# A change to a kernel

A Trainium2 kernel in Tile. Each change is traced through the code before it is run; then its result is given, and at the end why.

## The inputs

From the reference program:

~~~python
D_MODEL = 1024
BATCH = 1
SEQ = 1024
DEPTH = 1
HEAD_DIM = 64
DIL_GROUPS = ((128, 1), (512, 4), (2048, 16))
N_DIL_GROUPS = 3
A_HEADS_PER_GROUP = 4
A_HEADS = N_DIL_GROUPS * A_HEADS_PER_GROUP
A_WIDTH = A_HEADS * HEAD_DIM
A_OUT = A_HEADS_PER_GROUP * HEAD_DIM
SB_HEADS = 8
SB_WIDTH = SB_HEADS * HEAD_DIM
BLOCK = 128
ROPE_THETA = 10000.0
MEM_LEN = 256
X_HEADS = 4
X_HEAD_DIM = 128
X_WIDTH = X_HEADS * X_HEAD_DIM
D_FF = ((8 * D_MODEL // 3 + 127) // 128) * 128
CONV_WIDTH = 3
EPS = 1e-6
IN_COLS = 3 * A_WIDTH + 3 * SB_WIDTH + 2 * D_MODEL
kernel_name = "hybrid_dilated_stickbreak_gated_block"
_drawn_inputs = setup_inputs
def setup_inputs(seed: int = 0) -> dict:
    key = jax.random.key(seed)
    ks = jax.random.split(key, 20)
    f32 = jnp.float32
    def w(k, shape, fan_in):
        return jax.random.normal(k, shape, f32) * (fan_in ** -0.5)
    def gain(k, shape):
        return 1.0 + 0.02 * jax.random.normal(k, shape, f32)
    L = DEPTH
    return {
        "x": jax.random.normal(ks[0], (BATCH, SEQ, D_MODEL), f32),
        "mem": jax.random.normal(ks[1], (BATCH, MEM_LEN, D_MODEL), f32),
        "ln_mix_g": gain(ks[2], (L, D_MODEL)),
        "w_in": w(ks[3], (L, D_MODEL, IN_COLS), D_MODEL),
        "b_gate": 0.02 * jax.random.normal(ks[4], (L, 2 * D_MODEL), f32),
        "w_branch_a": w(ks[5], (L, A_OUT, D_MODEL), A_OUT),
        "w_branch_b": w(ks[6], (L, SB_WIDTH, D_MODEL), SB_WIDTH),
        "w_out": w(ks[7], (L, D_MODEL, D_MODEL), D_MODEL),
        "ln_x_g": gain(ks[8], (L, D_MODEL)),
        "ln_mem_g": gain(ks[9], (L, D_MODEL)),
        "w_xq": w(ks[10], (L, D_MODEL, X_WIDTH), D_MODEL),
        "w_xkv": w(ks[11], (L, D_MODEL, 2 * X_WIDTH), D_MODEL),
        "w_xo": w(ks[12], (L, X_WIDTH, D_MODEL), X_WIDTH),
        "ln_ffn_g": gain(ks[13], (L, D_MODEL)),
        "w_up": w(ks[14], (L, D_MODEL, 2 * D_FF), D_MODEL),
        "conv_w": w(ks[15], (L, CONV_WIDTH, 2 * D_FF), CONV_WIDTH),
        "conv_b": 0.02 * jax.random.normal(ks[16], (L, 2 * D_FF), f32),
        "w_down": w(ks[17], (L, D_FF, D_MODEL), D_FF),
        "ln_f_g": gain(ks[18], (D_MODEL,)),
    }
def setup_inputs(seed=0):
    import zlib
    import numpy as np
    out = dict(_drawn_inputs(seed))
    spreads = {}
    factors = {'ln_mix_g': 5.767,
     'b_gate': 8.0,
     'ln_x_g': 8.0,
     'ln_mem_g': 8.0,
     'ln_ffn_g': 3.783,
     'conv_b': 3.973,
     'ln_f_g': 2.902}
    for name, (base, spread) in spreads.items():
        noise = np.random.default_rng([zlib.crc32(name.encode()), seed]).standard_normal(out[name].shape)
        drawn = base * np.exp(spread * noise) if base else spread * noise
        out[name] = __import__('jax').numpy.asarray(drawn.astype(out[name].dtype))
    for name, factor in factors.items():
        out[name] = (out[name] * factor).astype(out[name].dtype)
    return out
~~~

## The kernel

This version passes the check below.

~~~python
from contextlib import ExitStack
import concourse.bass as bass
import concourse.tile as tile
from concourse import mybir
from concourse._compat import with_exitstack
F32 = mybir.dt.float32
F32R = mybir.dt.float32r
AF = mybir.ActivationFunctionType
ALU = mybir.AluOpType
PSUM = bass.MemoryType.PSUM
DRAM = bass.MemoryType.DRAM
P = 128
T = 1024
D = 1024
NK = D // P
HT = 512
MEM = 256
EPS = 1e-6
NEG = -1.0e30
DIL = (1, 4, 16)
NA = 6
NS = 4
DFF = 2816
NF = DFF // P
OW = 132
NST = 11
NOST = 5
GATES = (0, 0, 0, 0, 0, 0, 1, 1, 1)
TAIL_MIX = 4
V_MIX, V_X, V_MEM, V_FFN, V_BG, V_CB, V_CW, V_N = 0, 8, 16, 24, 32, 48, 92, 224
@with_exitstack
def hybrid_layer(ctx: ExitStack, tc: tile.TileContext, x, xT, mem, memT, w_in, w_br, w_out, w_xq, w_xk, w_xv, w_xo, w_up,
                 w_down, vecs, ln_f, consts, tabs, out):
    nc = tc.nc
    cp = ctx.enter_context(tc.tile_pool(name="cp", bufs=1))
    dp = ctx.enter_context(tc.tile_pool(name="dp", bufs=1, space=DRAM))
    bp = ctx.enter_context(tc.tile_pool(name="bp", bufs=1))
    pp = ctx.enter_context(tc.tile_pool(name="pp", bufs=1, space=PSUM))
    ident = cp.tile([P, P], F32, name="ident")
    vec = cp.tile([P, V_N], F32, name="vec")
    neghalf = cp.tile([P, 8], F32, name="neghalf")
    ga_d = dp.tile([16, P, T], F32, name="ga_d")
    yt_d = dp.tile([6, P, T], F32, name="yt_d")
    o_d = dp.tile([T, NA * OW], F32, name="o_d")
    rs_d = dp.tile([T], F32, name="rs_d")
    def f(ap):
        return ap.bitcast(F32)
    def raw_w(dram, n=1024):
        raw = bp.tile([P, n], F32, tag="wr", name="wr", bufs=3)
        nc.sync.dma_start(raw, dram)
        return raw
    def split(raw):
        n = raw.shape[1]
        hi = bp.tile([P, n], F32R, tag="wh", name="wh", bufs=4)
        lo = bp.tile([P, n], F32R, tag="wl", name="wl", bufs=4)
        nc.scalar.activation(hi, raw, AF.Copy)
        nc.vector.tensor_tensor(lo, raw, f(hi), op=ALU.subtract)
        return hi, lo
    def wchunks(dram, n=1024, raw=None):
        raw = raw_w(dram, n) if raw is None else raw
        for c in range(0, n, 512):
            yield (c // P, ) + split(raw[:, c:min(n, c + 512)])
    def act2():
        hi = bp.tile([P, NK, HT], F32R, tag="a2h", name="a2h", bufs=2)
        lo = bp.tile([P, NK, HT], F32R, tag="a2l", name="a2l", bufs=2)
        return hi, lo
    def mm3(ps, wl, rl, first, last):
        (wh, wo), (rh, ro) = wl, rl
        nc.tensor.matmul(ps, wh, rh, start=first, stop=False)
        nc.tensor.matmul(ps, wh, ro, start=False, stop=False)
        nc.tensor.matmul(ps, wo, rh, start=False, stop=last)
    def hilo(hi, lo, ps, scale=None):
        if scale is None:
            nc.scalar.activation(hi, ps, AF.Copy)
            nc.vector.tensor_tensor(lo, ps, f(hi), op=ALU.subtract)
        else:
            nc.scalar.activation(hi, ps, AF.Copy, scale=scale)
            nc.vector.scalar_tensor_tensor(lo, ps, scale, f(hi), op0=ALU.mult, op1=ALU.subtract)
    def rstd(ss, n=1):
        nc.gpsimd.tensor_tensor(ss, ss, neghalf[:, :n], op=ALU.pow)
    def transpose_gain(xns, dst, gain):
        n = len(xns)
        for k in range(NK):
            tp = pp.tile([P, 512], F32, tag="tr", name="trg", bufs=2)
            for i, xn in enumerate(xns):
                nc.tensor.transpose(tp[:, i * P:(i + 1) * P], xn[:, k * P:(k + 1) * P], ident)
            hi, lo = dst(k)
            hilo(hi, lo, tp[:, :n * P], vec[:, gain + k:gain + k + 1])
    def row_bcast(cols, n):
        tp = pp.tile([P, 512], F32, tag="tr", name="trr", bufs=2)
        for i in range(n):
            nc.tensor.transpose(tp[:, i * P:(i + 1) * P], cols[:, i:i + 1].to_broadcast([P, P]), ident)
        return tp
    sa = ExitStack()
    ap = sa.enter_context(tc.tile_pool(name="ap", bufs=1, side="right"))
    nc.vector.memset(neghalf, -0.5)
    cst = ap.tile([P, 512], F32, name="cst")
    band = cst[:, 0:256]
    bdiag = cst[:, 256:384]
    strict = cst[:, 384:512]
    nT = [act2(), act2()]
    J0 = (0, 6, 12)
    nc.sync.dma_start(vec, vecs)
    raw0 = [raw_w(w_in[J0[0]])]
    ws0 = []
    for k in range(NK):
        xt = ap.tile([P, T], F32, tag="xs", name="xt", bufs=4)
        nc.sync.dma_start(xt, xT[k])
        if k < 2:
            raw0.append(raw_w(w_in[J0[k + 1]]))
        for h in range(2):
            hilo(nT[h][0][:, k], nT[h][1][:, k], xt[:, h * HT:(h + 1) * HT], vec[:, V_MIX + k:V_MIX + k + 1])
    nc.sync.dma_start(ident, consts[:, 0:P])
    nc.sync.dma_start(cst, consts[:, P:])
    rs8 = ap.tile([P, 8], F32, name="rs8")
    for t in range(8):
        xk = ap.tile([P, D], F32, tag="kg", name="xk", bufs=4)
        nc.sync.dma_start(xk, x[t * P:(t + 1) * P, :])
        nc.scalar.activation(xk, xk, AF.Square, accum_out=rs8[:, t:t + 1])
    nc.vector.tensor_scalar(rs8, rs8, 1.0 / D, EPS, op0=ALU.mult, op1=ALU.add)
    rstd(rs8, 8)
    rbc = ap.tile([P, T], F32, name="rbc")
    for q in range(2):
        nc.vector.tensor_copy(rbc[:, q * HT:(q + 1) * HT], row_bcast(rs8[:, 4 * q:4 * q + 4], 4))
    zsc = ap.tile([P, 2, 8], F32, name="zsc")
    nc.vector.tensor_scalar(zsc[:, 0], rs8, 0.125, None, op0=ALU.mult)
    nc.vector.tensor_scalar(zsc[:, 1], rs8, -0.125, None, op0=ALU.mult)
    nc.gpsimd.dma_start(rs_d.rearrange("(t p) -> p t", p=P), rs8)
    rs_p1 = ap.tile([P, 8], F32, name="rs_p1")
    rs_p2 = ap.tile([P, 8], F32, name="rs_p2")
    for r in range(4):
        nc.gpsimd.dma_start(rs_p1[:, 2 * r:2 * r + 2], rs_d.rearrange("(c p r) -> r p c", c=2, r=4)[r])
    for e in range(2):
        nc.gpsimd.dma_start(rs_p2[e * 64:(e + 1) * 64], rs_d.rearrange("(l b e) -> e l b", b=8, e=2)[e])
    rs_perm = {1: rs8, 4: rs_p1, 16: rs_p2}
    def project(j):
        ps = [pp.tile([P, HT], F32, tag="mm", name="mm", bufs=3) for _ in range(2)]
        for k0, wh, wl in wchunks(w_in[j]):
            for h in range(2):
                for kk in range(4):
                    k, ks = k0 + kk, slice(kk * P, (kk + 1) * P)
                    mm3(ps[h], (wh[:, ks], wl[:, ks]), (nT[h][0][:, k], nT[h][1][:, k]), k == 0, k == NK - 1)
        return ps
    def project_first():
        bank = lambda tag, bufs: pp.tile([P, HT], F32, tag=tag, name="mm0", bufs=bufs)
        ps = [[bank("mm", 3), bank("mm", 3)], [bank("mm", 3), bank("av", 1)], [bank("zz", 2), bank("zz", 2)]]
        for c in range(2):
            ws = [split(raw0[j][:, c * 512:(c + 1) * 512]) for j in range(3)]
            for kk in range(4):
                k, ks = 4 * c + kk, slice(kk * P, (kk + 1) * P)
                for j in range(3):
                    for h in range(2):
                        mm3(ps[j][h], (ws[j][0][:, ks], ws[j][1][:, ks]), (nT[h][0][:, k], nT[h][1][:, k]), k == 0,
                            k == NK - 1)
        return dict(zip(J0, ps))
    ready = project_first()
    def projected(j):
        return ready.pop(j) if j in ready else project(j)
    def evac_rstd(j):
        ps = projected(j)
        xs = ap.tile([P, T], F32, tag="xs", name="xr", bufs=4)
        for h in range(2):
            hs = slice(h * HT, (h + 1) * HT)
            nc.vector.tensor_tensor(xs[:, hs], ps[h], rbc[:, hs], op=ALU.mult)
        return xs
    def gate(j):
        nc.gpsimd.dma_start(ga_d[j], evac_rstd(30 + j))
    def evac_perm(j, dil):
        ps = projected(j)
        xs = ap.tile([P, T], F32, tag="xs", name="xs", bufs=4)
        n = HT // dil
        for h in range(2):
            if dil == 1:
                nc.scalar.activation(xs[:, h * HT:(h + 1) * HT], ps[h], AF.Copy)
            else:
                nc.scalar.activation(xs.rearrange("p (r l) -> p r l", r=dil)[:, :, h * n:(h + 1) * n],
                                     ps[h].rearrange("p (l r) -> p r l", r=dil), AF.Copy)
        return xs
    def q_stacks(src):
        qa = ap.tile([P, T], F32R, tag="st", name="qa", bufs=NST)
        qb = ap.tile([P, T], F32R, tag="st", name="qb", bufs=NST)
        nc.scalar.activation(qa[0:64], src[0:64], AF.Copy)
        nc.scalar.activation(qb[64:128], src[64:128], AF.Copy)
        nc.vector.tensor_tensor(qa[64:128], src[0:64], f(qa[0:64]), op=ALU.subtract)
        nc.vector.tensor_tensor(qb[0:64], src[64:128], f(qb[64:128]), op=ALU.subtract)
        return qa, qb
    def k_stacks(src):
        res = []
        for lo, hi in ((0, 64), (64, 128)):
            kh = ap.tile([P, T], F32R, tag="st", name="kh", bufs=NST)
            kl = ap.tile([P, T], F32R, tag="st", name="kl", bufs=NST)
            a, b = slice(lo, hi), slice(64 - lo, 128 - lo)
            nc.scalar.activation(kh[a], src[a], AF.Copy)
            nc.vector.tensor_tensor(kl[a], src[a], f(kh[a]), op=ALU.subtract)
            nc.gpsimd.dma_start(kh[b], kh[a])
            nc.gpsimd.dma_start(kl[b], kl[a])
            res.append((kh, kl))
        return res
    def v_tokens(xs, rs):
        v = ap.tile([P, 8, P], F32, tag="v", name="v", bufs=2)
        for q in range(2):
            tp = pp.tile([P, 512], F32, tag="tr", name="trv", bufs=2)
            for i in range(4):
                nc.tensor.transpose(tp[:, i * P:(i + 1) * P], xs[:, (4 * q + i) * P:(4 * q + i + 1) * P], ident)
            nc.vector.tensor_tensor(v[:, 4 * q:4 * q + 4, :], tp.rearrange("p (a b) -> p a b", a=4),
                                    rs[:, 4 * q:4 * q + 4].unsqueeze(2).to_broadcast([P, 4, P]), op=ALU.mult)
        return v
    tab = {}
    def rope(xs, g):
        if g not in tab:
            c = ap.tile([P, T], F32, tag="cos", name="cos")
            s = ap.tile([P, T], F32, tag="sin", name="sin")
            nc.sync.dma_start(c, tabs[g, 0])
            nc.sync.dma_start(s, tabs[g, 1])
            rp = rbc.rearrange("p (l r) -> p r l", r=DIL[g])
            for tb in (c, s):
                tv = tb.rearrange("p (r l) -> p r l", r=DIL[g])
                nc.vector.tensor_tensor(tv, tv, rp, op=ALU.mult)
            tab[g] = (c, s)
        c, s = tab[g]
        xw = ap.tile([P, T], F32, tag="xs", name="xw", bufs=4)
        for b in range(4):
            o = (b ^ 1) * 32
            nc.gpsimd.dma_start(xw[b * 32:(b + 1) * 32], xs[o:o + 32])
        nc.vector.tensor_tensor(xs, xs, c, op=ALU.mult)
        nc.gpsimd.tensor_tensor(xw, xw, s, op=ALU.mult)
        nc.vector.tensor_tensor(xs, xs, xw, op=ALU.add)
        return xs
    pairs = {}
    def proj_pair(p):
        st = pairs[p] = {}
        dil = DIL[p // 2] if p < NA else 1
        jq, jk, jv = (p, 6 + p, 12 + p) if p < NA else (18 + p - NA, 22 + p - NA, 26 + p - NA)
        def do_q():
            xs = evac_perm(jq, dil)
            if p < NA:
                rope(xs, p // 2)
            st["q"] = q_stacks(xs)
        def do_k():
            if p < NA:
                xs = evac_perm(jk, dil)
                rope(xs, p // 2)
            else:
                xs = evac_rstd(jk)
            st["k"] = k_stacks(xs)
        def do_v():
            st["v"] = v_tokens(evac_perm(jv, dil), rs_perm[dil])
        return [do_q, do_k, do_v]
    def dil_scores(u):
        p, i = u["p"], u["i"]
        g, st = p // 2, pairs[p]
        if g == 2:
            win, c0, n, mask, blocks = (i // 2) * 256, (i % 2) * P, P, bdiag, [i]
        elif i % (8 if g == 0 else 2) == 0:
            win, c0, n, mask, blocks = i * P, 0, P, band[:, 128:256], [i]
        else:
            win, c0, n, mask, blocks = (i - 1) * P, 0, 256, band, [i - 1, i]
        ps = pp.tile([P, 512], F32, tag="zz", name="zs", bufs=2)
        sp = ap.tile([P, 2, 256], F32, tag="kg", name="sp", bufs=4)
        ost = ap.tile([P, OW], F32, tag="ost", name="ost", bufs=NOST)
        nm = ap.tile([P, 2], F32, tag="nm", name="nm", bufs=3)
        for a in range(2):
            q, (kh, kl) = st["q"][a], st["k"][a]
            z = ps[:, a * 256:(a + 1) * 256]
            ql = q[:, i * P:(i + 1) * P]
            nc.tensor.matmul(z, ql, kh[:, win:win + 256], start=True, stop=False)
            nc.tensor.matmul(z, ql, kl[:, win:win + 256], start=False, stop=True)
        for a in range(2):
            nc.vector.tensor_tensor_reduce(sp[:, a, :n], ps[:, a * 256 + c0:a * 256 + c0 + n], mask, 1.0, NEG * 2,
                                           ALU.add, ALU.max, ost[:, 128 + a:129 + a])
        nc.vector.tensor_scalar(nm, ost[:, 128:130], -0.125, None, op0=ALU.mult)
        for a in range(2):
            nc.scalar.activation(sp[:, a, :n], sp[:, a, :n], AF.Exp, scale=0.125, bias=nm[:, a:a + 1],
                                 accum_out=ost[:, 130 + a:131 + a])
        u.update(blocks=blocks, sp=sp, ost=ost)
    def dil_turn(u):
        nb, sp = len(u["blocks"]), u["sp"]
        tp = pp.tile([P, 512], F32, tag="tr", name="trp", bufs=2)
        for a in range(2):
            for b in range(nb):
                o = (a * nb + b) * P
                nc.tensor.transpose(tp[:, o:o + P], sp[:, a, b * P:(b + 1) * P], ident)
        pt = u["pt"] = ap.tile([P, 512], F32, tag="at", name="pt", bufs=4)
        nc.scalar.activation(pt[:, :2 * nb * P], tp[:, :2 * nb * P], AF.Copy)
    def dil_read(u):
        nb, pt, v = len(u["blocks"]), u["pt"], pairs[u["p"]]["v"]
        av = pp.tile([P, 512], F32, tag="av", name="avd", bufs=1)
        for b in range(nb):
            for a in range(2):
                o = (a * nb + b) * P
                nc.tensor.matmul(av[a * 64:(a + 1) * 64, 0:P], v[:, u["blocks"][b], a * 64:(a + 1) * 64], pt[:, o:o + P],
                                 start=b == 0, stop=b == nb - 1)
        ot = u["ot"] = ap.tile([P, P], F32, tag="ot", name="ot", bufs=2)
        nc.scalar.activation(ot, av[:, 0:P], AF.Copy)
    def dil_store(u):
        p, i, ost = u["p"], u["i"], u["ost"]
        to = pp.tile([P, 512], F32, tag="tr", name="tro", bufs=2)
        nc.tensor.transpose(to[:, 0:P], u["ot"], ident)
        nc.vector.tensor_copy(ost[:, 0:128], to[:, 0:P])
        cols = slice(p * OW, (p + 1) * OW)
        if p < 2:
            nc.gpsimd.dma_start(o_d[i * P:(i + 1) * P, cols], ost)
        elif p < 4:
            r, b = i // 2, i % 2
            nc.gpsimd.dma_start(o_d.rearrange("(l r) c -> r l c", r=4)[r, b * P:(b + 1) * P, cols], ost)
        else:
            for e in range(2):
                nc.gpsimd.dma_start(o_d.rearrange("(l r) c -> r l c", r=16)[2 * i + e, :, cols],
                                    ost[e * 64:(e + 1) * 64])
    dil = [dict(p=n // 8, i=n % 8) for n in range(8 * NA)]
    def dil_step(n):
        for d, stage in enumerate((dil_scores, dil_turn, dil_read, dil_store)):
            if 0 <= n - d < len(dil):
                stage(dil[n - d])
    def combine(t4):
        tps = [pp.tile([P, 512], F32, tag="tr", name="trc", bufs=2) for _ in range(2)]
        for q in range(4):
            t = t4 * 4 + q
            c = ap.tile([P, 3, 2, OW], F32, tag="kg", name="cmb", bufs=4)
            nc.gpsimd.dma_start(c.rearrange("p a b c -> p (a b c)"), o_d[t * P:(t + 1) * P, :])
            m = c[:, :, :, 128:130]
            l = c[:, :, :, 130:132]
            w = ap.tile([P, 8, 2, 2], F32, tag="cw", name="cw", bufs=2)
            mx = w[:, 3]
            nc.vector.tensor_tensor(mx, m[:, 0], m[:, 1], op=ALU.max)
            nc.vector.tensor_tensor(mx, mx, m[:, 2], op=ALU.max)
            e = w[:, 0:3]
            for g in range(3):
                nc.vector.tensor_tensor(e[:, g], m[:, g], mx, op=ALU.subtract)
            nc.scalar.activation(e.rearrange("p a b c -> p (a b c)"), e.rearrange("p a b c -> p (a b c)"), AF.Exp,
                                 scale=0.125)
            el = w[:, 4:7]
            for g in range(3):
                nc.vector.tensor_tensor(el[:, g], e[:, g], l[:, g], op=ALU.mult)
            nc.vector.tensor_tensor(el[:, 0], el[:, 0], el[:, 1], op=ALU.add)
            nc.vector.tensor_tensor(el[:, 0], el[:, 0], el[:, 2], op=ALU.add)
            nc.vector.reciprocal(w[:, 7], el[:, 0])
            y = ap.tile([P, 2, 2, 64], F32, tag="ost", name="ycmb", bufs=NOST)
            ys = ap.tile([P, 2, 2, 64], F32, tag="at", name="yscr", bufs=4)
            for g in range(3):
                nc.vector.tensor_tensor(e[:, g], e[:, g], w[:, 7], op=ALU.mult)
                dst = y if g == 0 else ys
                for b in range(2):
                    nc.vector.tensor_tensor(dst[:, b], c[:, g, b, 0:128].rearrange("p (h d) -> p h d", h=2),
                                            e[:, g, b].unsqueeze(2).to_broadcast([P, 2, 64]), op=ALU.mult)
                if g:
                    nc.vector.tensor_tensor(y, y, ys, op=ALU.add)
            for b in range(2):
                nc.tensor.transpose(tps[b][:, q * P:(q + 1) * P], y[:, b].rearrange("p h d -> p (h d)"), ident)
        for b in range(2):
            ye = ap.tile([P, 512], F32, tag="at", name="ye", bufs=4)
            nc.scalar.activation(ye, tps[b], AF.Copy)
            nc.gpsimd.dma_start(yt_d[b, :, t4 * HT:(t4 + 1) * HT], ye)
    av_cur = {}
    def sb_unit(p, i):
        st = pairs[p]
        L = P * (i + 1)
        if i % 4 == 0:
            av_cur[p] = pp.tile([P, 512], F32, tag="av", name="avs", bufs=1)
        av = av_cur[p]
        pieces = [(0, L)] if L <= 512 else ([(0, 384), (384, 640)] if L == 640 else [(0, 512), (512, L)])
        ats = []
        for a in range(2):
            q, (kh, kl) = st["q"][a], st["k"][a]
            ql = q[:, i * P:(i + 1) * P]
            kp = ap.tile([P, T], F32, tag="kg", name="kp", bufs=4)
            gg = ap.tile([P, T], F32, tag="kg", name="gg", bufs=4)
            for c0, c1 in pieces:
                z = pp.tile([P, 512], F32, tag="zz", name="zz", bufs=2)
                n = max(c1 - c0, 256)
                nc.tensor.matmul(z[:, :n], ql, kh[:, c0:c0 + n], start=True, stop=False)
                nc.tensor.matmul(z[:, :n], ql, kl[:, c0:c0 + n], start=False, stop=True)
                n = c1 - c0
                if c1 == L:
                    nc.vector.tensor_tensor(z[:, n - P:n], z[:, n - P:n], strict, op=ALU.add)
                nc.scalar.activation(kp[:, c0:c1], z[:, :n], AF.Sigmoid, scale=zsc[:, 1, i:i + 1])
                nc.scalar.activation(gg[:, c0:c1], z[:, :n], AF.Sigmoid, scale=zsc[:, 0, i:i + 1])
            rev = kp[:, L - 1::-1] if L == T else kp[:, 0:L][:, ::-1]
            nc.vector.tensor_tensor_scan(rev, rev, rev, 1.0, op0=ALU.mult, op1=ALU.bypass)
            nc.vector.tensor_tensor(gg[:, 0:L - 1], gg[:, 0:L - 1], kp[:, 1:L], op=ALU.mult)
            at = []
            for b0 in range(0, i + 1, 4):
                nb = min(4, i + 1 - b0)
                tp = pp.tile([P, 512], F32, tag="tr", name="tra", bufs=2)
                for b in range(nb):
                    nc.tensor.transpose(tp[:, b * P:(b + 1) * P], gg[:, (b0 + b) * P:(b0 + b + 1) * P], ident)
                s = ap.tile([P, 512], F32, tag="at", name="at", bufs=4)
                nc.scalar.activation(s[:, :nb * P], tp[:, :nb * P], AF.Copy)
                at.append(s)
            ats.append(at)
        for b in range(i + 1):
            for a in range(2):
                nc.tensor.matmul(av[a * 64:(a + 1) * 64, (i % 4) * P:(i % 4 + 1) * P],
                                 st["v"][:, b, a * 64:(a + 1) * 64], ats[a][b // 4][:, (b % 4) * P:(b % 4 + 1) * P],
                                 start=b == 0, stop=b == i)
        if i % 4 == 3:
            ye = ap.tile([P, 512], F32, tag="at", name="ye", bufs=4)
            nc.vector.tensor_copy(ye, av)
            nc.gpsimd.dma_start(yt_d[2 + p - NA, :, (i // 4) * HT:(i // 4 + 1) * HT], ye)
    for fn in proj_pair(0):
        fn()
    gates = list(range(16))
    for p in range(NA + NS):
        units = [(dil_step, (8 * p + i,)) if p < NA else (sb_unit, (p, i)) for i in range(8)]
        if p == NA:
            units = [(dil_step, (8 * NA + i,)) for i in range(3)] + [(combine, (0,)), (combine, (1,))] + units
        gemms = [(fn, ()) for fn in proj_pair(p + 1)] if p + 1 < NA + NS else []
        ng = len(gates) if p == NA + NS - 1 else GATES[p]
        for _ in range(ng):
            gemms.append((gate, (gates.pop(0),)))
        nu, ngm = len(units), len(gemms)
        if p == NA + NS - 1:
            ngm = TAIL_MIX
        k = 0
        for u, (fn, a) in enumerate(units):
            while k < ngm and k * nu <= u * ngm:
                gemms[k][0](*gemms[k][1])
                k += 1
            fn(*a)
        while k < len(gemms):
            gemms[k][0](*gemms[k][1])
            k += 1
    def quad(name):
        return [pp.tile([P, HT], F32, tag="mm", name=name, bufs=3) for _ in range(3)] + [
            pp.tile([P, HT], F32, tag="av", name=name, bufs=1)]
    def tok_gemm(th, ch, nkg, wdram, lhs, done):
        ps = quad("mmt")
        for kg in range(nkg):
            ws = list(wchunks(wdram[ch, kg]))
            lh = [lhs(2 * kg + kk) for kk in range(2)]
            for t in range(4):
                ts_ = slice(t * P, (t + 1) * P)
                for kk in range(2):
                    lhi, llo = lh[kk]
                    mm3(ps[t], (lhi[:, ts_], llo[:, ts_]), ws[kk][1:], kg == 0 and kk == 0, kg == nkg - 1 and kk == 1)
        for t in range(4):
            done(4 * th + t, ch, ps[t])
    ssq = {}
    def residual(t, ch, ps):
        hs = h[t][:, ch * HT:(ch + 1) * HT]
        nc.vector.tensor_tensor(hs, ps, hs, op=ALU.add)
        if ch == 0:
            ssq[t] = bp.tile([P, 2], F32, tag="ss", name="ss", bufs=16)
        ss = ssq[t]
        nc.scalar.activation(ps, hs, AF.Square, accum_out=ss[:, ch:ch + 1])
        nc.vector.tensor_scalar(ss[:, ch:ch + 1], ss[:, ch:ch + 1], 1.0 / D, ss[:, 0:1] if ch else EPS, op0=ALU.mult,
                                op1=ALU.add)
        if ch:
            rstd(ss[:, 1:2])
    def norm_T(th, gain, scaled):
        hi, lo = act2()
        xns = []
        for t in range(4 * th, 4 * th + 4):
            rs = ssq[t][:, 1:2]
            if scaled:
                xn = xp.tile([P, D], F32, tag="xb", name="xn", bufs=NXB)
                nc.vector.tensor_scalar(xn, h[t], rs, None, op0=ALU.mult)
                xns.append(xn)
            else:
                xns.append(h[t])
                nc.vector.tensor_scalar(rs, rs, XS, None, op0=ALU.mult)
        transpose_gain(xns, lambda k: (hi[:, k], lo[:, k]), gain)
        return hi, lo
    yT = []
    for j in range(6):
        raw = raw_w(yt_d[j])
        hi = ap.tile([P, T], F32R, tag="st", name="yh", bufs=NST)
        lo = ap.tile([P, T], F32R, tag="st" if j else "v", name="yl", bufs=NST if j else 2)
        nc.scalar.activation(hi, raw, AF.Copy)
        nc.vector.tensor_tensor(lo, raw, f(hi), op=ALU.subtract)
        yT.append((hi, lo))
    merged = [act2(), act2()]
    for m in range(NK):
        gs = []
        for j in (m, 8 + m):
            g = ap.tile([P, T], F32, tag="kg", name="g", bufs=4)
            nc.sync.dma_start(g, ga_d[j])
            nc.scalar.activation(g, g, AF.Sigmoid, bias=vec[:, V_BG + j:V_BG + j + 1])
            gs.append(g)
        ws = []
        for _, wh, wl in wchunks(w_br[m], 768):
            ws += [(wh[:, c:c + P], wl[:, c:c + P]) for c in range(0, wh.shape[1], P)]
        for th in range(2):
            hs = slice(th * HT, (th + 1) * HT)
            pa = pp.tile([P, HT], F32, tag="mm", name="pa", bufs=3)
            pbr = pp.tile([P, HT], F32, tag="mm", name="pbr", bufs=3)
            for j in range(6):
                yh, yl = yT[j]
                mm3(pa if j < 2 else pbr, ws[j], (yh[:, hs], yl[:, hs]), j in (0, 2), j in (1, 5))
            ga, gb = gs[0][:, hs], gs[1][:, hs]
            nc.vector.tensor_tensor(ga, pa, ga, op=ALU.mult)
            nc.vector.tensor_tensor(gb, pbr, gb, op=ALU.mult)
            nc.vector.tensor_tensor(ga, ga, gb, op=ALU.add)
            hilo(merged[th][0][:, m], merged[th][1][:, m], ga)
    sa.close()
    hpool = ctx.enter_context(tc.tile_pool(name="hpool", bufs=1))
    h = []
    for t in range(8):
        ht = hpool.tile([P, D], F32, name=f"h{t}")
        nc.gpsimd.dma_start(ht, x[t * P:(t + 1) * P, :])
        h.append(ht)
    xp = ctx.enter_context(tc.tile_pool(name="xp", bufs=1, side="right"))
    XS = P ** -0.5
    NXB = 14
    NEARLY = 2
    carry = xp.tile([P, 2 * NF, 2], F32, name="carry")
    gF = xp.tile([P, D], F32, name="gF")
    nc.gpsimd.dma_start(gF, bass.AP(tensor=ln_f.tensor, offset=ln_f.offset, ap=[[0, P], [1, D]]))
    def slot(shape, dt, name):
        return xp.tile(shape, dt, tag="xb", name=name, bufs=NXB)
    KV = {}
    def mem_kv():
        KT = KV["k"] = (slot([P, 4, MEM], F32R, "kth"), slot([P, 4, MEM], F32R, "ktl"))
        VM = KV["v"] = (slot([P, 2, HT], F32R, "vmh"), slot([P, 2, HT], F32R, "vml"))
        mh = [slot([P, 4, MEM], F32R, "mh") for _ in range(2)]
        ml = [slot([P, 4, MEM], F32R, "ml") for _ in range(2)]
        for c in range(2):
            mr = slot([P, 4, MEM], F32, "mr")
            nc.gpsimd.dma_start(mr, memT[c])
            for kk in range(4):
                g = V_MEM + 4 * c + kk
                hilo(mh[c][:, kk], ml[c][:, kk], mr[:, kk], vec[:, g:g + 1])
        rsm = xp.tile([P, 2], F32, name="rsm")
        for t in range(2):
            mt = slot([P, D], F32, "mt")
            nc.gpsimd.dma_start(mt, mem[t * P:(t + 1) * P, :])
            nc.scalar.activation(mt, mt, AF.Square, accum_out=rsm[:, t:t + 1])
        nc.vector.tensor_scalar(rsm, rsm, 1.0 / D, EPS, op0=ALU.mult, op1=ALU.add)
        rstd(rsm, 2)
        rbm = slot([P, MEM], F32, "rbm")
        nc.vector.tensor_copy(rbm, row_bcast(rsm, 2)[:, :MEM])
        for j in range(4):
            ps = pp.tile([P, MEM], F32, tag="mm", name="pk", bufs=3)
            for k0, wh, wl in wchunks(w_xk[j]):
                for kk in range(4):
                    k, ks = k0 + kk, slice(kk * P, (kk + 1) * P)
                    mm3(ps, (wh[:, ks], wl[:, ks]), (mh[k // 4][:, k % 4], ml[k // 4][:, k % 4]), k == 0, k == NK - 1)
            kf = slot([P, MEM], F32, "kf")
            nc.vector.tensor_tensor(kf, ps, rbm, op=ALU.mult)
            hilo(KT[0][:, j], KT[1][:, j], kf)
        ps = [pp.tile([P, HT], F32, tag="mm", name="pv", bufs=3) for _ in range(2)]
        for kg in range(4):
            for k0, wh, wl in wchunks(w_xv[kg]):
                k = 2 * kg + k0 // 4
                for t in range(2):
                    ts_ = slice(t * P, (t + 1) * P)
                    mm3(ps[t], (mh[k // 4][:, k % 4, ts_], ml[k // 4][:, k % 4, ts_]), (wh, wl), k == 0, k == NK - 1)
        for t in range(2):
            hilo(VM[0][:, t], VM[1][:, t], ps[t], rsm[:, t:t + 1])
    def w_out_half(th):
        hi, lo = merged[th]
        for ch in range(2):
            tok_gemm(th, ch, 4, w_out, lambda k: (hi[:, k], lo[:, k]), residual)
    def feat_gemm(ps, dram, n2):
        for k0, wh, wl in wchunks(dram):
            for kk in range(4):
                k, ks = k0 + kk, slice(kk * P, (kk + 1) * P)
                mm3(ps, (wh[:, ks], wl[:, ks]), (n2[0][:, k], n2[1][:, k]), k == 0, k == NK - 1)
    def pair_tile(name):
        t = slot([P, 2, HT], F32R, name)
        return t[:, 0], t[:, 1]
    def xq_half(n2):
        q = []
        for j in range(4):
            ps = pp.tile([P, HT], F32, tag="mm", name="pq", bufs=3)
            feat_gemm(ps, w_xq[j], n2)
            q.append(pair_tile("q"))
            hilo(*q[j], ps)
        return q
    def x_att(th, q):
        o, pts = [], {}
        KT, VM = KV["k"], KV["v"]
        def soft(hp, t):
            ts_ = slice(t * P, (t + 1) * P)
            z = pp.tile([P, 2, MEM], F32, tag="zz", name="zx", bufs=2)
            for e in range(2):
                hd = 2 * hp + e
                mm3(z[:, e], (q[hd][0][:, ts_], q[hd][1][:, ts_]), (KT[0][:, hd], KT[1][:, hd]), True, True)
            sc = ssq[4 * th + t][:, 1:2]
            sm = xp.tile([P, 3, 2], F32, tag="sm", name="sm", bufs=4)
            nc.vector.reduce_max(sm[:, 0], z, axis=mybir.AxisListType.X)
            nc.vector.tensor_scalar(sm[:, 0], sm[:, 0], sc, -1.0, op0=ALU.mult, op1=ALU.mult)
            if t % 2 == 0:
                pts[hp, t // 2] = slot([P, 2, 2, MEM], F32, "pr")
            pr = pts[hp, t // 2][:, t % 2]
            for e in range(2):
                nc.scalar.activation(pr[:, e], z[:, e], AF.Exp, scale=sc, bias=sm[:, 0, e:e + 1],
                                     accum_out=sm[:, 1, e:e + 1])
            nc.vector.reciprocal(sm[:, 2], sm[:, 1])
            for e in range(2):
                nc.vector.tensor_scalar(pr[:, e], pr[:, e], sm[:, 2, e:e + 1], None, op0=ALU.mult)
        def read(hp, e):
            hd = 2 * hp + e
            pl = []
            for mt in range(2):
                tp = pp.tile([P, 512], F32, tag="tr", name="trx", bufs=2)
                for t in range(4):
                    nc.tensor.transpose(tp[:, t * P:(t + 1) * P], pts[hp, t // 2][:, t % 2, e, mt * P:(mt + 1) * P], ident)
                pl.append(pair_tile("pt"))
                hilo(*pl[mt], tp)
            av = pp.tile([P, HT], F32, tag="zz", name="avx", bufs=2)
            for mt in range(2):
                vs = slice(hd * P, (hd + 1) * P)
                mm3(av, (VM[0][:, mt, vs], VM[1][:, mt, vs]), pl[mt], mt == 0, mt == 1)
            o.append(pair_tile("o"))
            hilo(*o[hd], av)
        for hp in range(2):
            for t in range(4):
                soft(hp, t)
            for e in range(2):
                read(hp, e)
        return o
    def xo_half(th, o):
        for ch in range(2):
            tok_gemm(th, ch, 2, w_xo, lambda k: o[k], residual)
    def up_pair(th, fp, acts):
        if fp < NEARLY:
            a2 = xp.tile([P, 2, HT], F32, tag="act", name="act", bufs=NEARLY)
        else:
            a2 = slot([P, 2, HT], F32, "act")
        for e in range(2):
            fi = 2 * fp + e
            ys = []
            for j in (fi, NF + fi):
                ps = pp.tile([P, HT], F32, tag="mm", name="pu", bufs=3)
                feat_gemm(ps, w_up[j], n3[th])
                u = xp.tile([P, HT + 2], F32, tag="u", name="u", bufs=2)
                y = xp.tile([P, HT], F32, tag="y", name="y", bufs=4)
                if th == 0:
                    nc.gpsimd.memset(u[:, 0:2], 0.0)
                else:
                    nc.gpsimd.tensor_copy(u[:, 0:2], carry[:, j])
                nc.scalar.activation(u[:, 2:], ps, AF.Copy)
                cw = V_CW + 3 * j
                nc.scalar.activation(y, ps, AF.Identity, scale=vec[:, cw + 2:cw + 3], bias=vec[:, V_CB + j:V_CB + j + 1])
                if th == 0:
                    nc.gpsimd.tensor_copy(carry[:, j], u[:, HT:HT + 2])
                nc.vector.scalar_tensor_tensor(y, u[:, 1:HT + 1], vec[:, cw + 1:cw + 2], y, op0=ALU.mult, op1=ALU.add)
                nc.vector.scalar_tensor_tensor(y, u[:, 0:HT], vec[:, cw:cw + 1], y, op0=ALU.mult, op1=ALU.add)
                ys.append(y)
            nc.scalar.activation(ys[0], ys[0], AF.Silu)
            nc.vector.tensor_tensor(a2[:, e], ys[0], ys[1], op=ALU.mult)
            acts.append(a2[:, e])
    def down_half(th, acts):
        fo = bp.tile([P, 4, D], F32, tag="a2h", name="fo", bufs=2)
        def lhs(k):
            hl = pair_tile("ahl")
            hilo(*hl, acts[k])
            return hl
        def final(t, ch, ps):
            residual(t, ch, ps)
            hs = slice(ch * HT, (ch + 1) * HT)
            ft = fo[:, t % 4]
            nc.vector.tensor_tensor(ft[:, hs], h[t][:, hs], gF[:, hs], op=ALU.mult)
            if ch:
                rs = ssq[t][:, 1:2]
                nc.vector.tensor_scalar(ft[:, 0:HT], ft[:, 0:HT], rs, None, op0=ALU.mult)
                nc.scalar.activation(ft[:, HT:], ft[:, HT:], AF.Copy, scale=rs)
                nc.sync.dma_start(out[t * P:(t + 1) * P, :], ft)
        for ch in range(2):
            tok_gemm(th, ch, NF // 2, w_down, lhs, final)
    NP_ = NF // 2
    w_out_half(0)
    n2 = [norm_T(0, V_X, False)]
    mem_kv()
    q0 = xq_half(n2[0])
    o0 = x_att(0, q0)
    w_out_half(1)
    n2.append(norm_T(1, V_X, False))
    xo_half(0, o0)
    n3 = [norm_T(0, V_FFN, True)]
    q1 = xq_half(n2[1])
    o1 = x_att(1, q1)
    acts = [[], []]
    for fp in range(NEARLY):
        up_pair(0, fp, acts[0])
    xo_half(1, o1)
    n3.append(norm_T(1, V_FFN, True))
    for fp in range(NEARLY, NP_):
        up_pair(0, fp, acts[0])
    down_half(0, acts[0])
    for fp in range(NP_):
        up_pair(1, fp, acts[1])
    down_half(1, acts[1])
def _tables():
    import numpy as np
    half = 32
    inv = (1.0 / (np.float32(10000.0) ** (np.arange(half, dtype=np.float32) * np.float32(2.0 / 64)))).astype(np.float32)
    ang = np.arange(T, dtype=np.float32)[:, None] * inv[None, :]
    cos, sin = np.cos(ang).astype(np.float32), np.sin(ang).astype(np.float32)
    c = np.concatenate([cos, cos, cos, cos], 1).T
    s = np.concatenate([-sin, sin, -sin, sin], 1).T
    tabs = np.stack([np.stack([a.reshape(P, T // d, d).transpose(0, 2, 1).reshape(P, T) for a in (c, s)]) for d in DIL])
    a = np.arange(P)[:, None]
    k = np.arange(256)[None, :]
    dist = a - k + P
    band = np.where((dist >= 0) & (dist <= P), 0.0, NEG)
    k = np.arange(P)[None, :]
    bd = np.where((a >= k) & (a // 64 == k // 64), 0.0, NEG)
    st = np.where(k < a, 0.0, NEG)
    consts = np.concatenate([np.eye(P), band, bd, st], 1).astype(np.float32)
    return np.ascontiguousarray(tabs.astype(np.float32)), np.ascontiguousarray(consts)
def _lay_out(i):
    import numpy as np
    a = {k: np.asarray(v) for k, v in i.items()}
    c = np.ascontiguousarray
    def feat(w, nk=None):
        k, n = w.shape
        return c(w.reshape(k // P, P, n // P, P).transpose(2, 1, 0, 3).reshape(n // P, P, k))
    def tok(w):
        k, n = w.shape
        return c(w.reshape(k // 256, 2, P, n // HT, HT).transpose(3, 0, 2, 1, 4).reshape(n // HT, k // 256, P, 1024))
    def col(v):
        return v.reshape(-1, P).T
    w_in = feat(a["w_in"][0])
    w_br = c(np.concatenate([feat(a["w_branch_a"][0]), feat(a["w_branch_b"][0])], 2))
    cw = a["conv_w"][0].reshape(3, 2 * NF, P).transpose(2, 1, 0).reshape(P, -1)
    vecs = c(np.concatenate([col(a["ln_mix_g"][0]), col(a["ln_x_g"][0]), col(a["ln_mem_g"][0]), col(a["ln_ffn_g"][0]),
                             col(a["b_gate"][0]), col(a["conv_b"][0]), cw], 1))
    tabs, consts = _tables()
    xkv = a["w_xkv"][0]
    return {
        "x": c(a["x"][0]), "xT": c(a["x"][0].T.reshape(NK, P, T)), "mem": c(a["mem"][0]),
        "memT": c(a["mem"][0].reshape(MEM, 2, 4, P).transpose(1, 3, 2, 0)), "w_in": w_in, "w_br": w_br, "w_out": tok(a["w_out"][0]),
        "w_xq": feat(a["w_xq"][0]), "w_xk": feat(xkv[:, :512]), "w_xv": tok(xkv[:, 512:])[0],
        "w_xo": tok(a["w_xo"][0]), "w_up": feat(a["w_up"][0]), "w_down": tok(a["w_down"][0]),
        "vecs": vecs, "ln_f": c(a["ln_f_g"]), "consts": consts, "tabs": tabs,
    }
def _program(arrays):
    import concourse.bacc as _bacc
    import concourse.tile as _tile
    from concourse import mybir as _mybir
    nc = _bacc.Bacc("TRN2", target_bir_lowering=False, num_devices=1)
    args = [nc.dram_tensor(f"in_{n}_dram", a.shape, _mybir.dt.from_np(a.dtype), kind="ExternalInput").ap()
            for n, a in arrays.items()]
    args.append(nc.dram_tensor("out_0_dram", (T, D), F32, kind="ExternalOutput").ap())
    with _tile.TileContext(nc, schedule_with_timeline_sim=True) as tc:
        hybrid_layer(tc, *args)
    return nc
def kernel(**inputs):
    from concourse.bass_utils import run_bass_kernel_spmd as _run
    arrays = _lay_out(inputs)
    nc = _program(arrays)
    r = _run(nc, [{f"in_{n}_dram": a for n, a in arrays.items()}], core_ids=[0])
    return r.results[0]["out_0_dram"].reshape(1, T, D)
~~~

## The check

Each version is built for the chip and then run in the instruction-level simulator with its race detector on. The run must end, and the outputs must be finite and agree with the reference within bounds. A version can fail by a data race, a semaphore race, a deadlock, NaN or inf, wrong values, a read of memory that it has not written, or a refusal by the build. The simulator fills memory that was never written with NaN and refuses most reads of bytes that still belong to an earlier tile. Tile gives a tile its slot at its first write; tiles of one tag take their slots in the order in which the code first writes them, while other ready work may be reordered; a deadlock over slots is found when the kernel is built. The race detector takes semaphore waits and drains, with what follows from them, as order. Queue order serves between TensorE's matmuls and transposes, except in the row-tile case below; on another engine it does not order a compute instruction's write after an earlier compute instruction's read, whatever the distance. It also counts as data races, when nothing orders them, two engines on one PSUM bank and 32-partition quadrant, reads included; two matmuls from different row tiles of one tiling mode into one bank and quadrant; and two Pool instructions in which different Q7 cores both read or both write the same 16 partitions, the cores being counted from each operand's start partition. A wait on an engine's compute instruction covers its earlier compute instructions. Most reads of SBUF or PSUM bytes last written under another tensor's name are refused, padding included.

## Change 1, to the kernel above

~~~diff
--- before.py
+++ after.py
@@ -185,17 +185,21 @@
         nc.vector.tensor_tensor(qb[0:64], src[64:128], f(qb[64:128]), op=ALU.subtract)
         return qa, qb
     def k_stacks(src):
-        res = []
-        for lo, hi in ((0, 64), (64, 128)):
-            kh = ap.tile([P, T], F32R, tag="st", name="kh", bufs=NST)
-            kl = ap.tile([P, T], F32R, tag="st", name="kl", bufs=NST)
-            a, b = slice(lo, hi), slice(64 - lo, 128 - lo)
-            nc.scalar.activation(kh[a], src[a], AF.Copy)
-            nc.vector.tensor_tensor(kl[a], src[a], f(kh[a]), op=ALU.subtract)
-            nc.gpsimd.dma_start(kh[b], kh[a])
-            nc.gpsimd.dma_start(kl[b], kl[a])
-            res.append((kh, kl))
-        return res
+        kl = ap.tile([P, T], F32R, tag="st", name="kl", bufs=NST)
+        kh = []
+        for r in (0, 64):
+            t = ap.tile([P, T], F32R, tag="st", name="kh", bufs=NST)
+            a, b = slice(r, r + 64), slice(64 - r, 128 - r)
+            nc.scalar.activation(t[a], src[a], AF.Copy)
+            nc.vector.tensor_tensor(kl[a], src[a], f(t[a]), op=ALU.subtract)
+            nc.gpsimd.dma_start(t[b], t[a])
+            kh.append((t, kl, a))
+        return kh
+    def qk(z, q, k, i, c0, n):
+        ql = q[:, i * P:(i + 1) * P]
+        kh, kl, rows = k
+        nc.tensor.matmul(z, ql, kh[:, c0:c0 + n], start=True, stop=False)
+        nc.tensor.matmul(z, ql[rows], kl[rows, c0:c0 + n], start=False, stop=True)
     def v_tokens(xs, rs):
         v = ap.tile([P, 8, P], F32, tag="v", name="v", bufs=2)
         for q in range(2):
@@ -260,11 +264,7 @@
         ost = ap.tile([P, OW], F32, tag="ost", name="ost", bufs=NOST)
         nm = ap.tile([P, 2], F32, tag="nm", name="nm", bufs=3)
         for a in range(2):
-            q, (kh, kl) = st["q"][a], st["k"][a]
-            z = ps[:, a * 256:(a + 1) * 256]
-            ql = q[:, i * P:(i + 1) * P]
-            nc.tensor.matmul(z, ql, kh[:, win:win + 256], start=True, stop=False)
-            nc.tensor.matmul(z, ql, kl[:, win:win + 256], start=False, stop=True)
+            qk(ps[:, a * 256:(a + 1) * 256], st["q"][a], st["k"][a], i, win, 256)
         for a in range(2):
             nc.vector.tensor_tensor_reduce(sp[:, a, :n], ps[:, a * 256 + c0:a * 256 + c0 + n], mask, 1.0, NEG * 2,
                                            ALU.add, ALU.max, ost[:, 128 + a:129 + a])
@@ -361,15 +361,12 @@
         pieces = [(0, L)] if L <= 512 else ([(0, 384), (384, 640)] if L == 640 else [(0, 512), (512, L)])
         ats = []
         for a in range(2):
-            q, (kh, kl) = st["q"][a], st["k"][a]
-            ql = q[:, i * P:(i + 1) * P]
             kp = ap.tile([P, T], F32, tag="kg", name="kp", bufs=4)
             gg = ap.tile([P, T], F32, tag="kg", name="gg", bufs=4)
             for c0, c1 in pieces:
                 z = pp.tile([P, 512], F32, tag="zz", name="zz", bufs=2)
                 n = max(c1 - c0, 256)
-                nc.tensor.matmul(z[:, :n], ql, kh[:, c0:c0 + n], start=True, stop=False)
-                nc.tensor.matmul(z[:, :n], ql, kl[:, c0:c0 + n], start=False, stop=True)
+                qk(z[:, :n], st["q"][a], st["k"][a], i, c0, n)
                 n = c1 - c0
                 if c1 == L:
                     nc.vector.tensor_tensor(z[:, n - P:n], z[:, n - P:n], strict, op=ALU.add)
@@ -509,7 +506,7 @@
     def slot(shape, dt, name):
         return xp.tile(shape, dt, tag="xb", name=name, bufs=NXB)
     KV = {}
-    def mem_kv():
+    def mem_prep():
         KT = KV["k"] = (slot([P, 4, MEM], F32R, "kth"), slot([P, 4, MEM], F32R, "ktl"))
         VM = KV["v"] = (slot([P, 2, HT], F32R, "vmh"), slot([P, 2, HT], F32R, "vml"))
         mh = [slot([P, 4, MEM], F32R, "mh") for _ in range(2)]
@@ -529,6 +526,9 @@
         rstd(rsm, 2)
         rbm = slot([P, MEM], F32, "rbm")
         nc.vector.tensor_copy(rbm, row_bcast(rsm, 2)[:, :MEM])
+        KV["m"] = mh, ml, rsm, rbm
+    def mem_kv():
+        KT, VM, (mh, ml, rsm, rbm) = KV["k"], KV["v"], KV["m"]
         for j in range(4):
             ps = pp.tile([P, MEM], F32, tag="mm", name="pk", bufs=3)
             for k0, wh, wl in wchunks(w_xk[j]):
@@ -660,6 +660,7 @@
         for ch in range(2):
             tok_gemm(th, ch, NF // 2, w_down, lhs, final)
     NP_ = NF // 2
+    mem_prep()
     w_out_half(0)
     n2 = [norm_T(0, V_X, False)]
     mem_kv()
@@ -672,11 +673,11 @@
     q1 = xq_half(n2[1])
     o1 = x_att(1, q1)
     acts = [[], []]
-    for fp in range(NEARLY):
+    for fp in range(NEARLY + 1):
         up_pair(0, fp, acts[0])
     xo_half(1, o1)
     n3.append(norm_T(1, V_FFN, True))
-    for fp in range(NEARLY, NP_):
+    for fp in range(NEARLY + 1, NP_):
         up_pair(0, fp, acts[0])
     down_half(0, acts[0])
     for fp in range(NP_):
~~~

### Trace

1. The hunks in order.
- `k_stacks`: one shared `kl` and two `kh` tiles per pair on tag "st" (3 tiles, formerly 4). The two DMAs `kl[b] <- kl[a]` go.
- `qk`, new: a 128-row matmul with `start=True`, then a 64-row matmul on `ql[rows]`, `kl[rows, ...]` into the same `z`.
- `dil_scores`: calls `qk` for a = 0, 1 into the column halves of one "zz" tile `ps` of [128, 512] fp32.
- `sb_unit`: calls `qk` into a fresh "zz" tile per piece and head.
- `mem_kv` is split. `mem_prep` holds the "xb" tiles `mh`, `ml`, `mr`, `mt`, `rbm`, the tile `rsm` and one "tr" tile, and runs before `w_out_half(0)`.
- The schedule runs `up_pair(0, 2)` before `xo_half(1, o1)`, which adds one "xb" tile there.

2. Is the arithmetic kept? `q_stacks` puts head 0 high in `qa[0:64]` and its low part in `qa[64:128]`. It puts head 1 high in `qb[64:128]` and its low part in `qb[0:64]`.
For r = 0, `t[0:64]` is k high of head 0, copied to `t[64:128]`, and `kl[0:64]` is its low part. For r = 64 the same holds with the halves swapped.
The first matmul gives (qh + ql)·kh. The second uses `rows` = 0:64 with `qa` and 64:128 with `qb`, which are the high q rows in both cases, so it adds qh·kl. Only ql·kl is dropped, the term that `mm3` drops as well, a product of two residuals. The values hold.

3. Are all reads written first? `kl[0:64]` is written on trip r = 0 and `kl[64:128]` on trip r = 64 by `tensor_tensor(kl[a], src[a], f(t[a]))`. Each head reads only its own half, so the removed DMAs fed nothing that is still read. The waits that go with them were those of the old `kl` matmuls on the DMA completions. The first matmul still waits on `dma_start(t[b], t[a])`. Both SBUF inputs of the subtraction start on partition r, in the same quadrant.

4. Are the new operands legal? `ql[rows]` is [64, 128] and `kl[rows, c0:c0 + n]` is [64, n], both starting on partition 0 or both on partition 64. The Trainium skill, "TensorE: Matmul & The Clock Gate", states that the row of the tile position follows the SBUF start partition of both operands, at 0, 32, 64 or 96. Both cases fit: head 0 runs on row tile 0 and head 1 on row tile 64 of the 64-row mode. Whether float32r restricts row tiles, the Trainium skill does not say, so no refusal can be shown from the printed lines. The output covers all 128 partitions, since `ql` has 128 columns.

5. `dil_scores`, first unit p = 0, i = 0, with `win` = 0. The tile `ps` is 512 × 4 = 2048 bytes per partition, exactly one bank. TensorE receives in order:
- M1: 128 rows, columns 0:256, start.
- M2: rows 0:64, columns 0:256, accumulate.
- M3: 128 rows, columns 256:512, start.
- M4: rows 64:128, columns 256:512, accumulate.
Do the written-bits survive? M3 clears the bits of the bank after M2 has closed the first group, and it leaves the data. M4 adds where M3 set the bits. In program order the sums are right.

6. Are M2 and M4 ordered? They come from different row tiles (0 and 64) of one tiling mode, and both write the same bank on all four quadrants. The Trainium skill, "PSUM — Partial Sum Buffer", states that different row tiles cannot use one bank at the same time, that software must synchronise them, and that the collision was measured. Disjoint columns do not separate them, because the unit is bank and quadrant.
What could order them? No instruction of another engine stands between M2 and M4: the `tensor_tensor_reduce` loop comes after all four matmuls, so no wait implies that M2 has finished. Tile gives two TensorE instructions on one tile queue order only, and the check does not accept queue order across row tiles. M3 lies between them but carries no wait on M2; it is linked to its neighbours by queue order alone. M4 may wait on the VectorE write of `kl[64:128]`, which comes from `k_stacks` and precedes M2.
A middle unit (p = 2, i = 3, `win` = 256) and the last (p = 5, i = 7, `win` = 768) have the same four matmuls, with reads ending at most at column 1024. The pair M2, M4 is unordered in all 48 units. This is a bank conflict counted as a data race. The old code used only 128-row matmuls here.

7. `sb_unit`. Each `qk` call has its own `z`, so one tile holds only one 64-row tile. For i = 0, head 0 takes one "zz" slot and head 1 the other. For i = 7, four tiles rotate through two banks, and head 1 reuses a bank of head 0. Reuse waits for the release of the earlier tile, which follows its two Sigmoid reads, and those wait on the 64-row matmul. A semaphore chain closes this place.

8. Tag "st". A pair now holds 2 + 3 = 5 tiles, so two pairs hold 10 of `NST` = 11. The old count was 6 per pair, so pressure falls. The `yT` tiles are unchanged.

9. `mem_prep` moved. It reads `memT`, `mem`, `vec`, `neghalf` and `ident`, all inputs or written in the first phase. In "xb" it first writes `mr`, `mh`, `ml`, `mt`, `rbm`: at most 2 + 4 + 2 + 1 = 9 of 14. `w_out_half(0)` and `norm_T(0, V_X, False)` take no "xb" slot. `KT` and `VM` get slots at their first writes in `mem_kv`. The "tr" tile of `row_bcast` is released by its `tensor_copy`. `KV["m"]` is set before `mem_kv` unpacks it.

10. The early `up_pair(0, 2)`. With `fp` = 2 not below `NEARLY`, `a2` takes an "xb" slot. Live at that point: `o1` (4 tiles, read by `xo_half(1, o1)`) and this one. `KT`, `VM`, `q1` and the `xn` of half 0 have had their last readers. `norm_T(1, V_FFN, True)` then adds 4 `xn`, for at most 9. In `down_half(0)` the "xb" tiles for fp = 2 to 10 number 9 as before, plus the `ahl` pairs. `acts[0]` keeps its order, fp 0, 1, 2, then 3 to 10. It reads `n3[0]`, already written, and takes no "a2h" slot. No slot cycle forms, and no pool grows.

11. Weighing. The values, the first writes, the slots and the space hold. The one fault is the pair M2 and M4 in `dil_scores`, two 64-row tiles writing one "zz" bank with no wait between them, met in the first dilated unit on every schedule. The doubts are whether M3 is taken as separating them and whether the build accepts a 64-row float32r operand. The forecast is a data race on the PSUM bank of `ps`.

Verdict before the run: it fails with a data race (chance of passing: 24 in 100).

### Result

The version failed with a data race.

~~~text
PsumBankConflict: PSUM bank conflict (core 0): PE WRITE(zs_501) and the earlier PE WRITE(zs_501) both use PSUM bank 6, partitions 0-31, and nothing orders them: the earlier instruction is PE instruction #250 and engine PE is only synchronized with PE instructions through #209. PSUM collision: two Tensor Engine matmuls from different row tiles (stationary operands at SBUF partitions 0 and 64, tiling mode 64x128) write the same PSUM bank quadrant (partitions 0-127 and 0-127) without ordering. The PE array runs different row tiles of one tiling mode concurrently; on trn2 this is NRT error 1004 (PSUM_COLLISION) at 4 or more fp32 columns per matmul and silently wrong sums at 1-2 columns.
Prior Instruction I-506 :  PE Matmult wait:S[DVE_49]>=45 out=[dt.float32@zs_501_set:[[512, 128], [1, 256]]] in=[dt.float32r@kl_399_set:[[1024, 64], [1, 256]], dt.float32r@qa_382_set:[[1024, 64], [1, 128]]] start_tensor_calc=False stop_tensor_calc=True tile_size=(64, 128) tile_position=(0, 0) 
Current Instruction I-508 :  PE Matmult wait:S[DVE_49]>=46 out=[dt.float32@zs_501_set+256:[[512, 128], [1, 256]]] in=[dt.float32r@kl_399_set+65536:[[1024, 64], [1, 256]], dt.float32r@qb_383_set+65536:[[1024, 64], [1, 128]]] start_tensor_calc=False stop_tensor_calc=True tile_size=(64, 128) tile_position=(64, 0)  update:S[PE_49]++1
~~~

## Trying a fix

Step 6 found this fault. I-506 is its M2 (`qa`, row tile 0) and I-508 its M4 (`qb`, row tile 64), both into bank 6 of `zs_501`, with PE synchronized only through #209. A repair must give each head in `dil_scores` its own bank, as `sb_unit` already does.

~~~diff
--- before.py
+++ after.py
@@ -260,12 +260,12 @@
         else:
             win, c0, n, mask, blocks = (i - 1) * P, 0, 256, band, [i - 1, i]
-        ps = pp.tile([P, 512], F32, tag="zz", name="zs", bufs=2)
+        ps = [pp.tile([P, 512], F32, tag="zz", name="zs", bufs=2) for _ in range(2)]
         sp = ap.tile([P, 2, 256], F32, tag="kg", name="sp", bufs=4)
         ost = ap.tile([P, OW], F32, tag="ost", name="ost", bufs=NOST)
         nm = ap.tile([P, 2], F32, tag="nm", name="nm", bufs=3)
         for a in range(2):
-            qk(ps[:, a * 256:(a + 1) * 256], st["q"][a], st["k"][a], i, win, 256)
+            qk(ps[a][:, 0:256], st["q"][a], st["k"][a], i, win, 256)
         for a in range(2):
-            nc.vector.tensor_tensor_reduce(sp[:, a, :n], ps[:, a * 256 + c0:a * 256 + c0 + n], mask, 1.0, NEG * 2,
+            nc.vector.tensor_tensor_reduce(sp[:, a, :n], ps[a][:, c0:c0 + n], mask, 1.0, NEG * 2,
                                            ALU.add, ALU.max, ost[:, 128 + a:129 + a])
         nc.vector.tensor_scalar(nm, ost[:, 128:130], -0.125, None, op0=ALU.mult)
~~~

Each "zz" bank now takes one 64-row matmul per tile, and its reuse waits for the VectorE reduce that follows that matmul. PSUM stays at 3 + 2 + 1 + 2 = 8 banks. A unit now needs both "zz" slots; each is freed by its own reduce, without needing the next unit, so no slot cycle appears. The remaining risk is a fault in the later phases, such as `mem_prep` or the early `up_pair`, that the first stop hid. Chance of passing: 85 in 100.

The patched version passed the check.

The whole kernel passes, so the shared `kl`, `qk`, `mem_prep` and the early `up_pair(0, 2)` hold in the check, though no run tested them singly; the patched version was not run on a chip. The patch cures the fault and keeps all of the change. It gives up an overlap: one dilated unit fills both "zz" slots, so the next unit's heads wait for this one's reduces. `sb_unit` needs no mending. The try said that a repair must give each head its own bank; that is one way, and a wait of M4 on M2 would order the pair as well.

## Why change 1 failed

Matmuls from different row tiles of one tiling mode may not write one PSUM bank and quadrant without a wait or an explicit drain between them, and disjoint columns do not help. The rule is the check's and that of the Trainium skill, "PSUM — Partial Sum Buffer". The earlier kernel shared the bank too, but all four matmuls used 128 rows, so queue order served.

On a chip such a collision is error 1004 at 4 or more fp32 columns per matmul, and these matmuls write 256. Whether the 128-row matmul between the two prevents their overlap there was not run.

The trace in hindsight. The forecast was right, by the real cause, and step 6 decided it. The results settle both doubts of step 11: the build accepted the 64-row float32r operands (`tile_size=(64, 128)`), and M3 does not count as order, since M2 is #250, past the last PE instruction that was synchronized. Step 6's remark that M4 may wait on the write of `kl[64:128]` fits `S[DVE_49]>=46` on I-508, likely that write. Steps 7 to 10 found no fault, and the pass of the patched version, which leaves `sb_unit`, `mem_prep` and the early `up_pair` as they were, bears that out.

To carry over. When a change slices matmul operands to fewer partitions with different start partitions, as here 64 rows at 0 and at 64, list every such matmul by its PSUM bank and the 32-partition quadrants that it writes. Two of them from different row tiles of one tiling mode may not share a bank and a quadrant without a wait or an explicit drain between them, even with disjoint columns.
